# A change to a kernel

A Trainium2 kernel in Tile. Each change is traced through the code before it is run; then its result is given, and at the end why.

## The inputs

From the reference program:

~~~python
D_MODEL = 1024
BATCH = 1
SEQ = 256
DEPTH = 2
GRID_W = 64
CTX_LEN = 256
N_MIXERS = 2
N_ATT_LAYERS = (DEPTH + 1) // 2
N_MLSTM_LAYERS = DEPTH // 2
ATT_HEADS = 8
ATT_KV_HEADS = 2
ATT_GROUP = ATT_HEADS // ATT_KV_HEADS
ATT_HEAD_DIM = D_MODEL // ATT_HEADS
ROPE_PAIRS_PER_AXIS = ATT_HEAD_DIM // 4
ROPE_THETA = 10000.0
Q_BLOCK = 128
MLSTM_HEADS = 4
MLSTM_V_DIM = D_MODEL // MLSTM_HEADS
MLSTM_QK_DIM = MLSTM_V_DIM // 2
MLSTM_CONV_W = 3
MLSTM_CHUNK = 64
D_FF = 2816
N_MOD = 9
DEEPNORM_ALPHA = (2.0 * DEPTH) ** 0.25
DEEPNORM_BETA = (8.0 * DEPTH) ** -0.25
LN_EPS = 1e-5
RMS_EPS = 1e-6
DEPTH_2 = 1
N_HEADS = 8
HEAD_DIM = 64
V_DIM = 2 * HEAD_DIM
QK_WIDTH = N_HEADS * 2 * HEAD_DIM
ATTN_WIDTH = N_HEADS * V_DIM
SUBLN_EPS = 1e-5
LRU_WIDTH = D_MODEL
LRU_BLOCKS = 16
LRU_BLOCK_W = LRU_WIDTH // LRU_BLOCKS
CONV_WIDTH = 4
LRU_C = 8.0
N_GROUPS = 4
EXPERTS_PER_GROUP = 8
N_EXPERTS = N_GROUPS * EXPERTS_PER_GROUP
TOP_K_INNER = 2
EXPERT_FF = 512
ROUTER_BIAS_SCALE = 0.01
def setup_inputs(seed=0):
    out = dict(first_inputs(seed))
    for name, value in second_inputs(seed + 1).items():
        if name != "x":
            out[name + "_2"] = value
    return out
def setup_inputs(seed=0):
    import zlib
    import numpy as np
    out = dict(_drawn_inputs(seed))
    spreads = {}
    factors = {'att_q_gain': 8.0,
     'att_k_gain': 8.0,
     'ml_conv_b': 8.0,
     'ml_norm_g': 8.0,
     'lam_q1_2': 8.0,
     'b_rg_2': 26.897,
     'b_ig_2': 5.445,
     'b_rt_group_2': 15.097,
     'b_rt_expert_2': 9.683,
     'g_ple_2': 6.895}
    for name, (base, spread) in spreads.items():
        noise = np.random.default_rng([zlib.crc32(name.encode()), seed]).standard_normal(out[name].shape)
        drawn = base * np.exp(spread * noise) if base else spread * noise
        out[name] = __import__('jax').numpy.asarray(drawn.astype(out[name].dtype))
    for name, factor in factors.items():
        out[name] = (out[name] * factor).astype(out[name].dtype)
    return out
~~~

## The kernel

This version passes the check below. Parts that the changes do not touch are left out, as marked.

~~~python
import math
from contextlib import ExitStack
import numpy as np
import concourse.bass as bass
import concourse.tile as tile
from concourse import mybir
FP = mybir.dt.float32
FR = mybir.dt.float32r
AF = mybir.ActivationFunctionType
OP = mybir.AluOpType
AX = mybir.AxisListType
D = 1024
NF = 22
ALPHA = 4.0 ** 0.25
LN_EPS = 1e-5
RMS_EPS = 1e-6
# ... lines 17 to 32 stand in the diff
CC = {}
NCC = {}
for _g, _l in (("con", (("ident", 128), ("onesD", 128), ("trif", 128), ("trib", 128))),
               ("rope", (("cos", 256), ("sin", 256))),
               ("con2", (("cmask", 512), ("prio", 8), ("before", 128), ("iota", 64)))):
    _n = 0
    for _name, _w in _l:
# ... lines 40 to 42 left out
class Act:
# ... lines 44 to 46 left out
    def tile(s, i):
        if s.t[i] is None:
            s.t[i] = s.k.slot(s.dt, name=s.name)
        return s.t[i]
    def __call__(s, c, lo=0, hi=None):
        o = (c % s.per) * s.nt
        return s.tile(c // s.per)[:, o + lo:o + (s.nt if hi is None else hi)]
class Split:
    def __init__(s, k, nt, name):
        s.h, s.l = Act(k, nt, FR, name + "h"), Act(k, nt, FR, name + "l")
class Kern:
    def __init__(s, tc, es, a):
        s.tc, s.nc, s.a, s.es = tc, tc.nc, a, es
        s.cst = s.pool(es, "cst", 1)
        s.ps = es.enter_context(tc.tile_pool(name="ps", bufs=8, space=bass.MemoryType.PSUM))
        nc = s.nc
        s.pc = s.cst.tile([128, NPC], FP, name="pc")
        nc.scalar.dma_start(s.pc, a["pc"])
        s.con = {}
        s.load_con("con", s.cst)
        s.ident = s.C("ident")
        s.onesD = s.C("onesD")
# ... lines 69 to 75 stand in the diff
    def load_con(s, g, pool):
        s.con[g] = pool.tile([128, NCC[g]], FP, name=g)
        s.nc.scalar.dma_start(s.con[g], s.a[g])
    def P(s, n):
        return s.pc[:, PC[n][0]:PC[n][1]]
    def pool(s, es, name, bufs, **k):
        return es.enter_context(s.tc.tile_pool(name=name, bufs=bufs, **k))
    def const(s, v):
        if v not in s.eps:
            t = s.cst.tile([128, 1], FP, name=f"k{len(s.eps)}")
            s.nc.gpsimd.memset(t, v)
            s.eps[v] = t
        return s.eps[v]
    def slot(s, dt=FP, n=1024, name="sl"):
        return s.pa.tile([128, 1040], dt, tag="a", name=name)[:, :n]
    def small(s, dt=FP, n=512, name="sm"):
        return s.pb.tile([128, 512], dt, tag="b", name=name)[:, :n]
    def bank(s, name="pb"):
        return s.ps.tile([128, 512], FP, tag="mm", name=name)
    def streams(s, es, units, raw=3, hl=5):
        s.wr = s.pool(es, "wr", raw)
        s.wh = s.pool(es, "wh", hl)
        s.stream, s.pos, s.ready = units, 0, []
    def _issue(s):
        nc = s.nc
        src, n, kind = s.stream[len(s.ready)]
        r = s.slot(n=n, name="araw") if kind == "r" else s.wr.tile([128, 1024], FP, tag="r", name="wraw")[:, :n]
        rv = r.rearrange("p (k c) -> p k c", k=src.shape[1]) if len(src.shape) == 3 else r
        s.tc.keep_in_program_order(nc.sync.dma_start(rv, src))
        if kind == "r":
            s.ready.append(r)
            return
        h = s.wh.tile([128, 1024], FR, tag="h", name="whi")[:, :n]
        l = s.wh.tile([128, 1024], FR, tag="l", name="wlo")[:, :n]
        nc.scalar.copy(h, r)
        nc.vector.tensor_sub(l, r, h.bitcast(FP))
        s.ready.append((h, l))
    def unit(s, w=None):
        while len(s.ready) < min(s.pos + 1 + s.LA, len(s.stream)):
# ... lines 115 to 127 left out
    def split(s, src, h, l):
        s.nc.scalar.copy(h, src)
        s.nc.vector.tensor_sub(l, src, h.bitcast(FP))
    def tproj(s, p, x, K, lo=0, hi=None, u=None):
        h, l = u or s.unit(128)
        for k in range(K):
            ins = s.mm3(p, (h[:, k], l[:, k]), x.h(k, lo, hi), x.l(k, lo, hi), k == 0, k == K - 1)
        return ins
# ... lines 136 to 161 left out
    def ada_steps(s, L, parts):
        nc = s.nc
        n = sum(w for _, w in parts) // 4
        st = {"i": 0}
# ... lines 166 to 176 left out
        def fin():
# ... lines 178 to 183 left out
            for pi, (c0, w) in enumerate(parts):
                gn = w // n
                ch = c0 // 128
                src = pt[:, :n].rearrange("p (t g x) -> p g t x", t=nt, g=4)[:, pi * gn:(pi + 1) * gn, :, 0:2]
# ... lines 188 to 198 left out
        for _ in range(n):
# ... lines 200 to 206 left out
    def coef(s, L, i, shift, scale, name):
# ... lines 208 to 210 left out
        bc = lambda ap: ap.unsqueeze(2).broadcast_to((128, 8, 2))
# ... lines 212 to 232 left out
    def stats(s, z, d):
# ... lines 234 to 241 left out
        sq = s.small(n=256, name="sq")
# ... lines 243 to 246 left out
    def ln_stats(s, z, eps=LN_EPS / ALPHA ** 2):
        nc = s.nc
        V = nc.vector
        mr = s.small(name="mr")
        nc.scalar.activation(mr[:, 0:1], s.SQ[z][:, 511:512], AF.Sqrt)
        pm = s.bank("pm")
        nc.tensor.matmul(pm, s.onesD, s.SQ[z], start=True, stop=True)
# ... lines 254 to 259 left out
        nc.scalar.activation(rs, rs, AF.Sqrt, bias=s.const(eps))
        V.reciprocal(rs, rs)
        return mean, rs
    def ln_apply(s, z, st, co, xo, slack=True, ds=range(8)):
# ... lines 264 to 284 left out
    def outs(s, x, K, nt, gate, last, ln, lo=0, fill=0):
# ... lines 286 to 299 left out
        def half(z, d):
            p = s.bank("py")[:, :256]
            ins = s.tproj(p, x, K, z * 256, z * 256 + 256, us[d - nb])
# ... lines 303 to 313 left out
        ins = half(1, nb)
# ... lines 315 to 322 left out
    def ffn(s, L, f, nt, skew, ln, lo=0, fill=0):
# ... lines 324 to 326 left out
        gate = None
        for part, (k0, kn) in enumerate(PARTS):
# ... lines 329 to 352 left out
            while j < kn:
                pa, pu = s.bank("pa")[:, :nt], s.bank("pu")[:, :nt]
# ... lines 355 to 360 left out
            if part == 0:
                gate = s.gatec(L, 2 + 6 * f, 0.5 / ALPHA, f"gc{L}{f}")
# ... lines 363 to 377 left out
    def load(s, dst, src):
        s.tc.keep_in_program_order(s.nc.sync.dma_start(dst, src))
    def attn(s, gate, ln):
        nc = s.nc
        V, A, G = nc.vector, nc.scalar, nc.gpsimd
# ... lines 383 to 398 left out
        def norms(ps, H):
            ss = s.st.tile([128, 4, 4], FP, tag="ss", name="ss")[:, :len(ps), :H]
            for j, p in enumerate(ps):
                sq = s.small(n=H * 128, name="sq")
# ... lines 403 to 407 left out
        def rope(p, rs, H, t, i, dst):
# ... lines 409 to 411 left out
            bc = lambda ap: ap.unsqueeze(1).broadcast_to((128, H, 128))
# ... lines 413 to 457 left out
        qT, es, pts = {}, {}, {}
        def queries(hd):
            qT[hd] = transposed(lambda t: qn[hd // 4][t // 2][:, t % 2, hd % 4])
        def scores(hd):
            kh, kl = kT[hd // 4]
            qh, ql = qT.pop(hd)
            mx = s.st.tile([128, 2, 4], FP, tag="mx", name="mx")
            ps = [s.bank("psc") for _ in range(3)]
# ... lines 466 to 511 left out
        for _ in q0:
# ... lines 513 to 535 left out
    def gates(s):
        nc = s.nc
        V, A = nc.vector, nc.scalar
# ... lines 539 to 542 left out
        gi, gf, t1, t2 = g36("gi"), g36("gf"), g36("t1"), g36("t2")
# ... lines 544 to 550 left out
        A.activation(t1, t1, AF.Exp, scale=-1.0)
        A.activation(t1, t1, AF.Ln, bias=1.0)
# ... lines 553 to 558 left out
        M = gi
        V.tensor_tensor(F, F, M, OP.add)
        A.activation(F, F, AF.Exp, scale=-1.0)
# ... lines 562 to 567 left out
        for dst, src in ((mrow, M), (Er, F)):
# ... lines 569 to 578 left out
    def mlstm(s, gate, ln):
        nc = s.nc
        V, A, G = nc.vector, nc.scalar, nc.gpsimd
        x = s.x
        cw = s.P("ml_conv_w").rearrange("p (j c) -> p j c", j=3)
        cb = s.P("ml_conv_b")
        def qk(c, nt, h, l):
            p = s.bank("pqk")[:, :nt]
            s.tproj(p, x, 8, 0, nt)
            xs = s.slot(n=1032, name="cx")
# ... lines 589 to 626 left out
        st = {}
        def weights(hd, dr):
            sb, mb = st[hd]
            r = dr * 32 + hd
            M = mb[:, dr * 256:(dr + 1) * 256]
            el = s.small(name="el").rearrange("p (c q) -> p c q", c=2)
            ec = s.small(name="ec").rearrange("p (c q) -> p c q", c=2)
            fc, ft = (0, 1) if dr == 0 else (1, 0)
            for c in range(2):
                A.activation(ec[:, c], M, AF.Exp, scale=-1.0, bias=acol[:, 2 + c, r:r + 1])
            for c in range(2):
                cc = slice(c * 128, c * 128 + 128)
                V.scalar_tensor_tensor(el[:, c, cc], M[:, cc], acol[:, c, r:r + 1], tri[dr], OP.subtract, OP.max)
                A.activation(el[:, c, cc], el[:, c, cc], AF.Exp, scale=-1.0)
            ff = slice(ft * 128, ft * 128 + 128)
            A.activation(el[:, fc, ff], M[:, ff], AF.Exp, scale=-1.0, bias=acol[:, fc, r:r + 1])
            whc = s.small(FR, name="whc")
            wlc = s.small(FR, name="wlc")
            whl = s.small(FR, name="whl")
            wll = s.small(FR, name="wll")
            ecf, elf = ec.rearrange("p c q -> p (c q)"), el.rearrange("p c q -> p (c q)")
            V.scalar_tensor_tensor(ecf, sb[1], sc, ecf, OP.mult, OP.mult)
            s.split(ecf, whc, wlc)
            for q0, q1 in (((0, 256), (384, 512)) if dr == 0 else ((0, 128), (256, 512))):
                V.scalar_tensor_tensor(elf[:, q0:q1], sb[0][:, q0:q1], sc, elf[:, q0:q1], OP.mult, OP.mult)
                s.split(elf[:, q0:q1], whl[:, q0:q1], wll[:, q0:q1])
            st[hd, dr] = whc, wlc, whl, wll
# ... lines 654 to 711 left out
        og = [s.slot(name="og") for _ in range(2)]
# ... lines 713 to 733 left out
        next(go)
        next(go)
        for hd in range(4):
            if hd:
                weights(hd, 1)
            values(hd, 0)
            for _ in range(2):
                next(go, None)
            if hd < 3:
                if hd:
                    scores(hd + 1)
                weights(hd + 1, 0)
            values(hd, 1)
            for _ in range(2):
                next(go, None)
# ... lines 749 to 752 left out
        s.outs(o, 8, 256, gate, True, ln)
    @staticmethod
    def mix_units(a):
        T = lambda c: (a["w2_t"][c], 1024, "w")
        out = [T(c) for c in range(16, 32)]
        out += [T(0), T(8)]
        out += [(a["w2_v"][b, kp], 1024, "w") for b in range(2) for kp in range(4)]
        for hd in range(8):
            if hd < 7:
                out += [T(hd + 1), T(9 + hd)]
            out += [T(32 + hd), T(40 + hd)]
        out += [(a["w_lru"][d], 1024, "w") for d in range(8)] + [(a["w_attn"][d], 1024, "w") for d in range(8)]
        return out + [(a["w_out2"][b, kp], 1024, "w") for b in range(2) for kp in range(4)]
    def mix_coef(s, g, b):
        G = s.nc.gpsimd
        c = s.cst.tile([128, 2, 8], FP, name="cmix")
        G.tensor_tensor(c[:, 0], g, s.P("g_mix"), OP.mult)
        G.tensor_tensor(c[:, 1], b, s.P("g_mix"), OP.mult)
        s.cmix = g, b, c[:, 0], c[:, 1]
    def mix_norm(s, st):
# ... lines 773 to 776 left out
        for d in range(8):
            n = s.h[0](d)
            if st:
                e = nc.gpsimd if d > 5 else nc.vector
                e.tensor_tensor(n, n, st[0], OP.subtract)
                e.tensor_tensor(n, n, st[1], OP.mult)
            sq = s.small(n=256, name="sq")
            nc.scalar.activation(sq, n, AF.Square, scale=g[:, d:d + 1], bias=b[:, d:d + 1])
            nc.tensor.matmul(pq, s.onesD, sq, start=(d == 0), stop=(d == 7))
        rs = s.small(n=256, name="rs2")
        nc.scalar.activation(rs, pq, AF.Sqrt, bias=s.const(RMS_EPS))
        nc.vector.reciprocal(rs, rs)
        s.x = Split(s, 256, "x")
        for d in range(8):
            nc.scalar.activation(xg(d), s.h[0](d), AF.Identity, scale=g2[:, d:d + 1], bias=b2[:, d:d + 1])
            nc.vector.tensor_mul(xg(d), xg(d), rs)
# ... lines 793 to 799 stand in the diff
        x = s.x
        def tp():
            p = s.bank("pz")[:, :256]
            s.tproj(p, x, 8)
            return p
        F = lambda n: Act(s, 256, FP, n)
        t8 = s.small(n=64, name="t8")
        sp, e1, e2, e3, sp4, sp8 = (t8[:, 8 * i:8 * i + 8] for i in range(6))
        lam = s.P("lam")
        A.activation(e1, lam, AF.Abs)
        A.activation(e1, e1, AF.Exp, scale=-1.0)
        V.tensor_scalar_add(e2, e1, 2.0)
        V.reciprocal(e2, e2)
# ... lines 813 to 820 left out
        V.scalar_tensor_tensor(sp, e3, 2.0, sp, OP.mult, OP.add)
        V.tensor_scalar_mul(sp4, sp, 4.0)
        V.tensor_scalar_mul(sp8, sp, -8.0)
        lv = s.small(name="lv")
        lj = lv[:, 256:320]
        lv = lv[:, :256].rearrange("p (i d) -> p i d", i=4)
        s.load(lv, a["lam4"].partition_broadcast(128))
        lm = s.st.tile([128, 4], FP, tag="lm", name="lm")
        for i in range(2):
            V.scalar_tensor_tensor(lj, lv[:, 2 * i], 1.0, lv[:, 2 * i + 1], OP.mult, OP.mult, accum_out=lm[:, i:i + 1])
        A.activation(lm[:, 0:2], lm[:, 0:2], AF.Exp)
# ... lines 832 to 834 left out
        V.tensor_scalar_mul(gsub, s.P("g_subln"), 0.8)
        bd = [s.slot(name="bd").rearrange("p (c w) -> p c w", c=8) for _ in range(2)]
        for i in range(2):
            s.load(bd[i], a["w_gates"][:, i])
        xc, rg, ig, av, gg = F("xc"), F("rg"), F("ig"), F("av"), F("gg")
        hg = Split(s, 256, "hg")
        cw = s.P("w_conv").rearrange("p (j c) -> p j c", j=4)
        cb, br, bi = s.P("b_conv"), s.P("b_rg"), s.P("b_ig")
        for c in range(8):
            p = tp()
            xp = s.small(n=259, name="cx")
            G.memset(xp[:, 0:3], 0.0)
            A.copy(xp[:, 3:], p)
            y = xc(c)
            A.activation(y, p, AF.Identity, bias=cb[:, c:c + 1], scale=cw[:, 3, c:c + 1])
            for j in range(3):
                V.scalar_tensor_tensor(y, xp[:, j:j + 256], cw[:, j, c:c + 1], y, OP.mult, OP.add)
        for c in range(8):
            A.activation(gg(c), tp(), AF.Gelu_apprx_tanh)
        for c in range(8):
# ... lines 855 to 857 left out
            A.activation(rg(c), p[:, :256], AF.Sigmoid, bias=br[:, c:c + 1])
            A.activation(ig(c), p[:, 256:], AF.Sigmoid, bias=bi[:, c:c + 1])
        def lru():
            for c in range(8):
                A.activation(av(c), rg(c), AF.Exp, scale=sp8[:, c:c + 1])
                A.activation(rg(c), rg(c), AF.Tanh, scale=sp4[:, c:c + 1])
                if c % 4 == 3:
                    G.tensor_tensor(ig.tile(c // 4), ig.tile(c // 4), xc.tile(c // 4), OP.mult)
# ... lines 866 to 891 left out
        def scores(hd):
# ... lines 893 to 902 left out
            for t in range(2):
# ... lines 904 to 907 left out
                mx = s.st.tile([128, 2, 2], FP, tag="mx2", name="mx2")
# ... lines 909 to 927 left out
        def values(hd):
# ... lines 929 to 934 left out
            sq = s.small(n=256, name="osq")
            A.activation(sq, po, AF.Square)
            return sq
        def square_sums(hd, sq):
            ss = s.bank("pss")[:, :2]
            for t in range(2):
                nc.tensor.matmul(ss[:, t:t + 1], sq[:, t * 128:(t + 1) * 128], s.const(1.0 / 128), start=True, stop=True)
            V.tensor_copy(ssq[:, 2 * hd:2 * hd + 2], ss)
        def gates(hd):
# ... lines 944 to 946 left out
            if hd % 2 == 0:
                sab[hd // 2] = s.slot(name="sab").rearrange("p (i h t) -> p i h t", h=2, i=2)
            A.copy(sab[hd // 2][:, :, hd % 2], p.rearrange("p (i t) -> p i t", i=2))
        rec = lru()
        queries(0)
        vh = [s.slot(FR, name="vh2") for _ in range(2)]
        vl = [s.slot(FR, name="vl2") for _ in range(2)]
        for b in range(2):
            banks = [(t, s.bank("pv")) for t in range(2)]
            s.nproj(banks, x)
            for t, p in banks:
                s.split(p, vh[t][:, b * 512:(b + 1) * 512], vl[t][:, b * 512:(b + 1) * 512])
            next(rec)
        pthl = []
        for i in range(2):
            sl = s.slot(FR, name="pt")
            pthl.append((sl[:, :512], sl[:, 512:]))
        for hl in pthl:
            for t in hl:
                V.tensor_copy(t[:, 256:384], s.const(0.0).broadcast_to((128, 128)))
        sq = None
        for i in range(9):
# ... lines 969 to 976 left out
            if sq is not None:
                square_sums(i - 2, sq)
            if i:
                sq = values(i - 1)
            for _ in range(2):
                next(rec, None)
        for _ in rec:
            pass
        s.x = x = None
        for t in range(2):
            for b in range(2):
                p = s.bank("ptx")
                for j in range(4):
                    nc.tensor.transpose(p[:, j * 128:(j + 1) * 128], xs(b * 4 + j)[:, t * 128:(t + 1) * 128], s.ident)
                A.copy(x2[t][:, b * 512:(b + 1) * 512], p)
        mix = F("mix")
        for i in range(4):
            A.activation(sab[i], sab[i], AF.Sigmoid)
        for d in range(8):
# ... lines 996 to 1001 stand in the diff
                V.reciprocal(ssq, ssq)
        o = Split(s, 256, "o")
        for hd in range(8):
            pb = s.bank("pb")[:, :256]
            for t in range(2):
                dg = s.small(n=128, name="dg")
                V.tensor_scalar_mul(dg, s.ident, ssq[:, 2 * hd + t:2 * hd + t + 1])
                nc.tensor.matmul(pb[:, t * 128:(t + 1) * 128], s.const(1.0).broadcast_to((128, 128)), dg, start=True, stop=True)
            V.scalar_tensor_tensor(ot(hd), pb, gsub, ot(hd), OP.mult, OP.mult)
            s.split(ot(hd), o.h(hd), o.l(hd))
        mx = Split(s, 256, "mx")
        for d in range(8):
            p = s.bank("pa")[:, :256]
# ... lines 1015 to 1030 stand in the diff
        for pr in pairs:
            for kk in range(4):
                for nm in ("w_e_gate", "w_e_up"):
                    for i in range(2):
                        out.append(a[nm][2 * pr + i].rearrange("(k p) f -> p k f", p=128)[:, 2 * kk:2 * kk + 2])
            for k in range(4):
                for i in range(2):
                    out.append(a["w_e_down"][2 * pr + i, k * 128:(k + 1) * 128, None, :])
# ... lines 1039 to 1117 stand in the diff
            V.tensor_tensor(tmp, vals, bc(mx, n), OP.is_equal)
            V.tensor_tensor(tmp, tmp, s.C("prio")[:, 8 - n:].unsqueeze(1).broadcast_to((128, 2, n)), OP.mult)
            V.tensor_reduce(m1, tmp, AX.X, OP.max)
            V.tensor_tensor(dst, tmp, bc(m1, n), OP.is_equal)
        gl = lg[:, :, 0:4]
# ... lines 1123 to 1148 stand in the diff
        nc.tensor.matmul(pp[:, 32:64], s.C("before"), M[:, 1], start=True, stop=False)
        nc.tensor.matmul(pp[:, 32:64], ones, M[:, 0], start=False, stop=True)
        nc.tensor.matmul(pp[:, 64:96], ones, M[:, 0], start=True, stop=False)
# ... lines 1152 to 1180 stand in the diff
                V.tensor_tensor(oh[:, t], iota.unsqueeze(1).broadcast_to((128, 4, 64)),
                                pm[:, t, 4 * q:4 * q + 4].unsqueeze(2).broadcast_to((128, 4, 64)), OP.is_equal)
            xe = Act(s, 256, FP, "xe")
            for d in range(0, 8, 2):
                p = s.bank("pxe")
                for j in range(2):
                    for t in range(2):
                        dd = slice((d + j) * 128, (d + j + 1) * 128)
# ... lines 1189 to 1195 stand in the diff
                wo = s.small(n=256, name="wo").rearrange("p (t i c) -> p t i c", t=2, i=2)
                for t in range(2):
                    for i in range(2):
                        V.tensor_scalar(wo[:, t, i], iota, pm[:, t, e0 + i:e0 + i + 1], cw[:, t, e0 + i:e0 + i + 1], OP.is_equal, OP.mult)
                    nc.tensor.transpose(pc[:, t * 128:(t + 1) * 128], wo[:, t].rearrange("p i c -> p (i c)"), s.ident)
                cwt = s.small(n=256, name="cwt")
                A.copy(cwt, pc[:, :256])
                pg, pu = s.bank("peg"), s.bank("peu")
                for kk in range(4):
                    for p in (pg, pu):
                        w = [s.munit() for _ in range(2)]
                        for k2 in range(2):
                            k = 2 * kk + k2
                            for i in range(2):
                                c0 = (2 * pr + i) * 64
                                nc.tensor.matmul(p[64 * i:64 * i + 64], xe(k)[:, c0:c0 + 64], w[i][:, k2], start=(k == 0), stop=(k == 7),
                                                 tile_position=(0, 64 * i))
                hh = s.small(name="hh")
                A.activation(hh, pg, AF.Silu)
                V.tensor_mul(hh, hh, pu)
                pt = s.bank("pht")
                for k in range(4):
                    nc.tensor.transpose(pt[:, k * 128:(k + 1) * 128], hh[:, k * 128:(k + 1) * 128], s.ident)
                hT = s.small(name="hT").rearrange("p (k c) -> p k c", k=4)
                A.copy(hT, pt.rearrange("p (k c) -> p k c", k=4))
                py = [s.bank("pey") for _ in range(2)]
                for k in range(4):
                    w = [s.munit() for _ in range(2)]
# ... lines 1224 to 1227 left out
                ye = s.slot(name="ye")
                for b in range(2):
                    A.copy(ye[:, b * 512:(b + 1) * 512], py[b])
                for t in range(2):
                    for b in range(2):
                        pc = s.bank("pyc")
                        bb = slice(b * 512, b * 512 + 512)
                        nc.tensor.matmul(pc, cwt[:, t * 128:(t + 1) * 128], ye[:, bb], start=True, stop=True)
# ... lines 1236 to 1251 stand in the diff
        a = s.a
        return [a["w_pp"][b].rearrange("p (k c) -> p k c", k=2) for b in range(2)] + \
               [a["w_pg"][b, kp].rearrange("p (k c) -> p k c", k=2) for b in range(2) for kp in range(4)]
    def ple_load(s, sl):
        s.pT = sl.rearrange("p (k t) -> p k t", k=2)
        s.load(s.pT, s.a["pT"].rearrange("(k p) t -> p k t", p=128))
    def ple_pre(s):
        nc = s.nc
        late = lambda dt, n: s.slot(dt, name=n) if s.w2 is None else s.w2.tile([128, 1024], dt, tag="w2", name=n)
        s.pp = [late(FP, "pp") for _ in range(2)]
        for b in range(2):
            w = s.munit()
            for t in range(2):
# ... lines 1265 to 1267 left out
                nc.scalar.copy(s.pp[t][:, b * 512:(b + 1) * 512], p)
        s.keep = [t[:, :1] for t in s.pp]
        s.wg = []
        for i in range(8):
            r = s.munit()
            h = s.slot(FR, name="wpgh").rearrange("p (k c) -> p k c", k=2)
            l = late(FR, "wpgl").rearrange("p (k c) -> p k c", k=2)
# ... lines 1275 to 1285 stand in the diff
            p = s.bank("ptt")[:, :256]
            for t in range(2):
# ... lines 1288 to 1294 stand in the diff
                p = s.bank("pgate")
                bb = slice(b * 512, b * 512 + 512)
                s.nproj([(t, p)], x, s.wg[4 * b:4 * b + 4])
                sg = s.small(name="sg")
                A.activation(sg, p, AF.Sigmoid, scale=ss[:, t:t + 1])
                V.tensor_mul(sg, sg, s.pp[t][:, bb])
                V.tensor_add(x2[t][:, bb], x2[t][:, bb], sg)
                A.activation(sg, x2[t][:, bb], AF.Square, accum_out=s2[:, t, b:b + 1])
            V.tensor_tensor(s2[:, t, 0:1], s2[:, t, 0:1], s2[:, t, 1:2], OP.add)
            A.activation(s2[:, t, 0:1], s2[:, t, 0:1], AF.Sqrt, bias=s.const(RMS_EPS), scale=1.0 / D)
            V.reciprocal(s2[:, t, 0:1], s2[:, t, 0:1])
            V.scalar_tensor_tensor(x2[t], x2[t], s2[:, t, 0:1], gf, OP.mult, OP.mult)
            nc.sync.dma_start(out[t * 128:(t + 1) * 128], x2[t])
# ... lines 1308 to 1310 left out
def body(tc, a, stages, dbg=None):
    nc = tc.nc
    with ExitStack() as es:
        s = Kern(tc, es, a)
        s.st = s.pool(es, "st", 4)
        s.pa = s.pool(es, "pa", NA)
        s.pb = s.pool(es, "pb", NB)
        run = lambda n: n in stages
        first, rest = ada_plan()
        u = []
        if run("f00"):
# ... lines 1322 to 1328 left out
            fu = iter(fu)
            def take(n):
                for _ in range(min(n, len(needs))):
                    if needs.pop(0):
                        u.append(next(fu))
            gs = s.ffn_units(a, 0, 0)
            for i, g in enumerate(gs):
# ... lines 1336 to 1340 left out
        units = {"att": s.attn_units, "ml": s.mlstm_units, "mix": s.mix_units}
# ... lines 1342 to 1347 left out
        ew = es.enter_context(ExitStack())
        s.streams(ew, u)
# ... lines 1350 to 1354 left out
        if run("f00"):
            s.ada_setup()
            s.one0 = s.cst.tile([128, 8, 2], FP, name="one0")
            for q, (L, p) in enumerate(first):
# ... lines 1359 to 1361 left out
                dd = slice(2 * q, 2 * q + 2)
# ... lines 1363 to 1365 left out
        def norm(L, i, co, nt, hout=True, lo=0):
            st = {}
            def ln(z, stt, ds=range(8)):
                if z is None:
# ... lines 1370 to 1374 left out
                if 7 in ds and (hout or z == 0):
                    s.later.append(lambda: s.ln_affine(z, L, i, nc.gpsimd))
            return ln
        if run("f00"):
# ... lines 1379 to 1381 left out
        if run("att"):
            s.attn(s.gatec(0, 5, 1 / ALPHA, "ga"), norm(0, 1, lambda: (s.m(0, 6), s.m(0, 7)), 512))
        if run("f01"):
            s.ffn(0, 1, 512, True, norm(0, 2, lambda: (s.m(1, 0), s.m(1, 1)), 512))
        if run("f10"):
            s.ffn(1, 0, 512, True, norm(1, 0, lambda: (s.m(1, 3), s.m(1, 4)), 512, hout=False))
        if run("ml"):
            s.mlstm(s.gatec(1, 5, 1 / ALPHA, "gm"), norm(1, 1, lambda: (s.m(1, 6), s.m(1, 7)), 256))
        if run("f11"):
            def fin(z, stt):
                if z is None:
# ... lines 1393 to 1395 left out
            s.ffn(1, 1, 256, False, fin)
        if run("mix") or run("moe") or run("out"):
            if stages[0] == "mix":
                nc.sync.dma_start(s.h[0].tile(0).rearrange("p (k t) -> p k t", t=256), h0[:, 0:4, :256])
                nc.sync.dma_start(s.h[0].tile(1).rearrange("p (k t) -> p k t", t=256), h0[:, 4:8, :256])
            s.con["con2"] = s.slot(n=NCC["con2"], name="con2")
            s.load(s.con["con2"], a["con2"])
# ... lines 1403 to 1432 stand in the diff
                s.ple(x2, a["out"])
            elif dbg is not None:
                for t in range(2):
                    nc.sync.dma_start(dbg[t * 128:(t + 1) * 128], x2[t])
        elif dbg is not None:
            s.do_later()
            for z in range(1 if "ml" in stages else 2):
# ... lines 1440 to 1442 left out
def cols(v):
    v = np.asarray(v).reshape(-1, 8, 128)
    return v.transpose(2, 0, 1).reshape(128, -1)
def constants():
    c = {g: np.zeros((128, n), np.float32) for g, n in NCC.items()}
    put = lambda n, v: c[CC[n][0]].__setitem__((slice(None), slice(*CC[n][1:])), v)
    put("ident", np.eye(128))
    put("onesD", np.full((128, 128), 1.0 / D))
# ... lines 1451 to 1457 left out
    put("cos", lay(cos))
    put("sin", lay(sin))
    i = np.arange(128)
    put("trif", np.where(i[:, None] <= i[None, :], 0.0, 3e38))
    put("trib", np.where(i[:, None] >= i[None, :], 0.0, 3e38))
    k = np.arange(256)
    msk = np.stack([np.where(k[None] <= (t * 128 + i)[:, None], 3e38, np.finfo(np.float32).min) for t in range(2)], 1)
    put("cmask", msk.reshape(128, 512))
    put("prio", np.arange(8, 0, -1.0)[None])
    put("before", i[:, None] < i[None, :])
    put("iota", np.arange(64.0)[None])
    return c
def prep(inp):
    g = {k: np.asarray(v) for k, v in inp.items()}
    o = {}
    o["h0"] = np.ascontiguousarray(np.concatenate([g["x"][0].T, g["ctx"][0].T], 1))
    pc = np.zeros((128, NPC), np.float32)
    put = lambda n, v: pc.__setitem__((slice(None), slice(*PC[n])), v)
    put("c", cols(g["c"]))
    put("cc", cols(g["c_ctx"]))
    put("ada_b", cols(g["ada_b"].reshape(2, 9 * D)))
    put("ln_g", cols(g["ln_g"]))
    put("ln_b", cols(g["ln_b"]))
    put("ml_conv_w", cols(g["ml_conv_w"]))
    put("ml_conv_b", cols(g["ml_conv_b"]))
    put("ml_norm_g", cols(g["ml_norm_g"]))
    put("g_mix", cols(g["g_mix_2"]))
    put("w_conv", cols(g["w_conv_2"]))
    put("b_conv", cols(g["b_conv_2"]))
    put("lam", cols(g["lru_lambda_2"]))
# ... lines 1488 to 1493 stand in the diff
        pc[r * 32:r * 32 + 4, PC["gate_b"][0]] = gb[i]
    o["pc"] = pc
    o.update(constants())
    o["ada_w"] = g["ada_w"]
    st = lambda w: np.ascontiguousarray(w.reshape(w.shape[0] // 128, 128, -1, 128).transpose(2, 1, 0, 3).reshape(w.shape[1] // 128, 128, -1))
    mv = lambda w: np.ascontiguousarray(w.reshape(4, 2, 128, -1, 512).transpose(3, 0, 2, 1, 4).reshape(w.shape[1] // 512, 4, 128, 1024))
    o["ffn_in"] = np.stack([np.stack([st(g["ffn_w_in"][L, f]) for f in range(2)]) for L in range(2)])
# ... lines 1501 to 1507 left out
    for r, i in enumerate((0, 2, 1, 3)):
# ... lines 1509 to 1514 left out
    o["w_lru"], o["w_attn"] = st(g["w_lru_br_2"][0]), st(g["w_attn_br_2"][0])
    o["w_out2"] = mv(g["w_out_2"][0])
    bd = np.zeros((128, 2, 8, 128), np.float32)
    for i, n in enumerate(("w_rg_2", "w_ig_2")):
        for c in range(8):
            for z in range(2):
# ... lines 1521 to 1527 stand in the diff
    for n in ("w_e_gate", "w_e_up", "w_e_down"):
        o[n] = g[n + "_2"][0]
    o["pT"] = np.ascontiguousarray(g["p_2"][0, 0].T)
    o["w_pg"] = mv(g["w_ple_gate_2"][0])
    o["w_pp"] = np.ascontiguousarray(g["w_ple_proj_2"][0].reshape(2, 128, 2, 512).transpose(2, 1, 0, 3).reshape(2, 128, 1024))
    sw = lambda v: v.reshape(2, 2, 32)[:, ::-1].reshape(128)
# ... lines 1534 to 1536 left out
STAGES = ("f00", "att", "f01", "f10", "ml", "f11", "mix", "moe", "out")
def kernel(**inputs):
# ... lines 1539 to 1542 left out
    a = {n[3:]: nc.dram_tensor(n, v.shape, mybir.dt.from_np(v.dtype), kind="ExternalInput").ap() for n, v in arrays.items()}
    a["out"] = nc.dram_tensor("out_0", (256, D), FP, kind="ExternalOutput").ap()
# ... lines 1545 to 1547 left out
    return r.results[0]["out_0"].reshape(1, 256, D)
~~~

## The check

Each version is built for the chip and then run in the instruction-level simulator with its race detector on. The run must end, and the outputs must be finite and agree with the reference within bounds. A version can fail by a data race, a semaphore race, a deadlock, NaN or inf, wrong values, a read of memory that it has not written, or a refusal by the build. The simulator fills memory that was never written with NaN and refuses most reads of bytes that still belong to an earlier tile. Tile gives a tile its slot at its first write; tiles of one tag take their slots in the order in which the code first writes them, while other ready work may be reordered; a deadlock over slots is found when the kernel is built.

## Change 1, to the kernel above

~~~diff
--- before.py
+++ after.py
@@ -17,16 +17,16 @@
 PARTS = ((0, 8), (8, 7), (15, 7))
 NA, NB, NW2 = 28, 14, 12
 FILL, FILLP = 2, 5
-LAM = 26
-MG = 10
-PL = 16
+NE = 14
+LAM = NE + NW2 - 1
+PL = 14
 NQ = 4
 SK, SP = 3, 2
 PC = {}
 _n = 0
 for _name, _w in (("c", 8), ("cc", 8), ("ada_b", 144), ("ln_g", 48), ("ln_b", 48), ("ml_conv_w", 24),
                   ("ml_conv_b", 8), ("ml_norm_g", 8), ("g_mix", 8), ("w_conv", 32), ("b_conv", 8), ("lam", 8),
-                  ("b_rg", 8), ("b_ig", 8), ("gate_b", 1), ("g_subln", 1), ("g_ple", 8)):
+                  ("b_rg", 8), ("b_ig", 8), ("gate_b", 1), ("g_subln", 1), ("g_ple", 8), ("g_moe", 8)):
     PC[_name] = (_n, _n + _w)
     _n += _w
 NPC = _n
@@ -69,7 +69,7 @@
         s.eps = {}
         s.LA = 3
         s.later = []
-        s.mgates, s.keep = [], []
+        s.keep = []
     def C(s, n):
         g, i, j = CC[n]
         return s.con[g][:, i:j]
@@ -793,7 +793,7 @@
             s.split(xg(d), s.x.h(d), s.x.l(d))
         for d in range(8):
             nc.scalar.activation(s.h[0](d), s.h[0](d), AF.Identity, scale=g[:, d:d + 1], bias=b[:, d:d + 1])
-    def mixer(s, xs, x2):
+    def mixer(s, xs, x2, rt):
         nc = s.nc
         a = s.a
         V, G, A = nc.vector, nc.gpsimd, nc.scalar
@@ -996,6 +996,8 @@
             p = s.bank("pl")[:, :256]
             s.tproj(p, hg, 8)
             V.tensor_mul(mix(d), sab[d // 2][:, 1, d % 2], p)
+            if d > 1:
+                s.missue()
             if d == 0:
                 square_sums(7, sq)
                 A.activation(ssq, ssq, AF.Sqrt, bias=s.const(1e-5))
@@ -1015,16 +1017,23 @@
             s.tproj(p, o, 8)
             sga = sab[d // 2][:, 0, d % 2]
             V.tensor_mul(sga, sga, p)
-            ins = G.tensor_tensor(mix(d), mix(d), sga, OP.add)
+            G.tensor_tensor(mix(d), mix(d), sga, OP.add)
             s.split(mix(d), mx.h(d), mx.l(d))
-            if d == 4:
-                s.mgates = [ins]
+            if d > 1:
+                s.missue()
+        next(rt)
         for b in range(2):
             banks = [(t, s.bank("pw")) for t in range(2)]
             s.nproj(banks, mx)
             for t, p in banks:
                 bb = slice(b * 512, b * 512 + 512)
                 V.tensor_add(x2[t][:, bb], x2[t][:, bb], p)
+            if b == 0:
+                s.missue(NE - 12)
+            else:
+                mx = None
+                s.end_streams()
+            next(rt)
     @staticmethod
     def moe_units(a, pairs):
         out = []
@@ -1039,79 +1048,58 @@
         return out
     def mstream(s, units, la):
         s.mun, s.mready, s.mpos, s.mla = units, [], 0, la
-    def missue(s, gate=None):
-        n = len(s.mready)
-        if n == len(s.mun):
-            return
-        src = s.mun[n]
-        ar = s.w2 is None or s.mla < 3 or n % 2 == 0 and n < 24 * 16 or n > 24 * 16 + 1
-        if ar:
-            t = s.slot(name="mw")
-        else:
-            t = s.w2.tile([128, 1024], FP, tag="w2", name="mw2")
-        v = t.rearrange("p (k c) -> p k c", k=src.shape[1])
-        ins = nc_dma = s.nc.sync.dma_start(v, src)
-        s.tc.keep_in_program_order(ins)
-        if ar:
-            g = s.mgates[0 if n < 2 * MG else -1] if s.mgates else None
-            if g is not None:
-                s.tc.add_manual_dep(ins.ins, g.ins.name,
-                                    mybir.DependencyInfo(mybir.DependencyClass.NoSync, mybir.DependencyReason.DATA), reason="gate")
-        s.mready.append(v)
+    def missue(s, n=1):
+        for src, pool in s.mun[len(s.mready):len(s.mready) + n]:
+            t = s.slot(name="mw") if pool == "a" else s.w2.tile([128, 1024], FP, tag="w2", name="mw2")
+            v = t.rearrange("p (k c) -> p k c", k=src.shape[1])
+            s.load(v, src)
+            s.mready.append(v)
     def munit(s):
-        while len(s.mready) < min(s.mpos + 1 + s.mla, len(s.mun)):
-            s.missue()
+        s.missue(s.mpos + 1 + s.mla - len(s.mready))
         u = s.mready[s.mpos]
         s.mready[s.mpos] = None
         s.mpos += 1
         return u
-    def rms_scale(s, x, name):
-        nc = s.nc
-        ss = s.st.tile([128, 2], FP, tag=name, name=name)
-        for t in range(2):
-            sq = s.slot(name="sqn")
-            nc.scalar.activation(sq, x[t], AF.Square, accum_out=ss[:, t:t + 1])
-        nc.scalar.activation(ss, ss, AF.Sqrt, bias=s.const(RMS_EPS), scale=1.0 / D)
-        nc.vector.reciprocal(ss, ss)
-        return ss
     def route(s, x2):
         nc = s.nc
         a = s.a
         V, G, A = nc.vector, nc.gpsimd, nc.scalar
         bc = lambda ap, n: ap.unsqueeze(2).broadcast_to((128, 2, n))
-        gmo = s.slot(name="gmo")
-        s.load(gmo, a["g_moe"].partition_broadcast(128))
         wr = s.slot(n=836, name="wrt")
         wrt = wr[:, :288].rearrange("p (k e) -> p k e", e=36)
         brt = wr[:, 288:324]
         s.load(wrt, a["w_rt"])
         s.ple_load(wr[:, 324:])
         s.load(brt, a["b_rt"].partition_broadcast(128))
-        ss = s.rms_scale(x2, "mss")
-        tn = [s.slot(name="tn") for _ in range(2)]
-        th = [s.slot(FR, name="th") for _ in range(2)]
-        tl = [s.slot(FR, name="tl") for _ in range(2)]
+        G.tensor_tensor(wrt, wrt, s.P("g_moe").unsqueeze(2).broadcast_to((128, 8, 36)), OP.mult)
+        sq2 = s.st.tile([128, 2, 2], FP, tag="sq2", name="sq2")
         tT = Act(s, 256, FP, "tT")
-        for t in range(2):
-            V.scalar_tensor_tensor(tn[t], x2[t], ss[:, t:t + 1], gmo, OP.mult, OP.mult)
-        for d in range(0, 8, 2):
-            p = s.bank("ptt")
-            for j in range(2):
-                for t in range(2):
-                    nc.tensor.transpose(p[:, j * 256 + t * 128:j * 256 + t * 128 + 128],
-                                        tn[t][:, (d + j) * 128:(d + j + 1) * 128], s.ident)
-            ins = A.copy(tT.tile(d // 4)[:, (d % 4) * 256:(d % 4) * 256 + 512], p)
-        s.mgates.append(ins)
-        for t in range(2):
-            s.split(tn[t], th[t], tl[t])
-        pl = s.bank("plg")
+        pl = s.ps.tile([128, 512], FP, tag="mm", name="plg")
+        yield
+        for b in range(2):
+            for t in range(2):
+                A.activation(s.small(name="sqn"), x2[t][:, b * 512:(b + 1) * 512], AF.Square, accum_out=sq2[:, t, b:b + 1])
+            for d in range(4 * b, 4 * b + 4, 2):
+                p = s.bank("ptt")
+                for j in range(2):
+                    for t in range(2):
+                        nc.tensor.transpose(p[:, j * 256 + t * 128:j * 256 + t * 128 + 128],
+                                            x2[t][:, (d + j) * 128:(d + j + 1) * 128], s.ident)
+                V.tensor_copy(tT.tile(d // 4)[:, (d % 4) * 256:(d % 4) * 256 + 512], p)
+            if b == 0:
+                yield
         for t in range(2):
             for k in range(8):
                 nc.tensor.matmul(pl[:, t * 36:(t + 1) * 36], tT(k)[:, t * 128:(t + 1) * 128], wrt[:, k], start=(k == 0), stop=(k == 7))
+        ss = s.st.tile([128, 2], FP, tag="mss", name="mss")
+        V.tensor_tensor(ss, sq2[:, :, 0], sq2[:, :, 1], OP.add)
+        A.activation(ss, ss, AF.Sqrt, bias=s.const(RMS_EPS), scale=1.0 / D)
+        V.reciprocal(ss, ss)
         T = lambda n, w=8: s.rt.tile([128, 2, w], FP, name=n)
         M, cw, pm = T("M", 32), T("cw", 32), T("pm", 32)
         lg = T("lg", 36)
-        V.tensor_tensor(lg, pl[:, :72].rearrange("p (t e) -> p t e", t=2), brt.unsqueeze(1).broadcast_to((128, 2, 36)), OP.add)
+        for t in range(2):
+            V.scalar_tensor_tensor(lg[:, t], pl[:, t * 36:(t + 1) * 36], ss[:, t:t + 1], brt, OP.mult, OP.add)
         one2 = lambda n: s.rt.tile([128, 2], FP, name=n)
         m1, gx, gw, t1, t2, w1, w2 = (one2(n) for n in ("rm1", "gx", "gw", "rt1", "rt2", "w1", "w2"))
         def first(vals, mx, n, dst, tmp):
@@ -1123,26 +1111,18 @@
         og, o1, o2, tm, fs, eg = T("og", 4), T("o1"), T("o2"), T("tm"), T("fs"), T("eg", 4)
         V.tensor_reduce(gx, gl, AX.X, OP.max)
         first(gl, gx, 4, og, tm[:, :, :4])
-        V.tensor_tensor(eg, gl, bc(gx, 4), OP.subtract)
-        A.activation(eg, eg, AF.Exp)
-        V.tensor_reduce(gw, eg, AX.X, OP.add)
-        V.reciprocal(gw, gw)
-        for g in range(4):
-            fg = lg[:, :, 4 + 8 * g:12 + 8 * g]
-            if g == 0:
-                V.tensor_tensor(fs, fg, bc(og[:, :, 0], 8), OP.mult)
-            else:
-                V.tensor_tensor(tm, fg, bc(og[:, :, g], 8), OP.mult)
-                V.tensor_tensor(fs, fs, tm, OP.add)
+        f4 = T("f4", 32).rearrange("p t (g e) -> p t g e", e=8)
+        ob = og.unsqueeze(3).broadcast_to((128, 2, 4, 8))
+        V.tensor_tensor(f4, lg[:, :, 4:].rearrange("p t (g e) -> p t g e", e=8), ob, OP.mult)
+        V.tensor_reduce(fs, f4.rearrange("p t g e -> p t e g"), AX.X, OP.add)
         V.tensor_reduce(t1, fs, AX.X, OP.max)
         first(fs, t1, 8, o1, tm)
         V.scalar_tensor_tensor(fs, o1, -3e38, fs, OP.mult, OP.add)
         V.tensor_reduce(t2, fs, AX.X, OP.max)
         first(fs, t2, 8, o2, tm)
         V.tensor_tensor(tm, o1, o2, OP.add)
-        for g in range(4):
-            gg = slice(8 * g, 8 * g + 8)
-            V.tensor_tensor(M[:, :, gg], tm, bc(og[:, :, g], 8), OP.mult)
+        eb = lambda ap: ap.unsqueeze(2).broadcast_to((128, 2, 4, 8))
+        V.tensor_tensor(M.rearrange("p t (g e) -> p t g e", e=8), eb(tm), ob, OP.mult)
         pp = s.bank("ppos")
         ones = s.const(1.0).broadcast_to((128, 128))
         nc.tensor.matmul(pp[:, 0:32], s.C("before"), M[:, 0], start=True, stop=True)
@@ -1152,29 +1132,40 @@
         nc.tensor.matmul(pp[:, 64:96], ones, M[:, 1], start=False, stop=True)
         V.scalar_tensor_tensor(pm, pp[:, 0:64].rearrange("p (t e) -> p t e", t=2), 1.0, M, OP.add, OP.mult)
         V.tensor_scalar_add(pm, pm, -1.0)
-        V.tensor_sub(t2, t2, t1)
-        A.activation(t2, t2, AF.Exp)
-        V.tensor_scalar_add(w1, t2, 1.0)
-        V.reciprocal(w1, w1)
-        V.tensor_mul(w1, w1, gw)
-        V.tensor_mul(w2, w1, t2)
-        V.tensor_tensor(o1, o1, bc(w1, 8), OP.mult)
-        V.tensor_tensor(o2, o2, bc(w2, 8), OP.mult)
-        V.tensor_tensor(o1, o1, o2, OP.add)
-        for g in range(4):
-            V.tensor_tensor(cw[:, :, 8 * g:8 * g + 8], o1, bc(og[:, :, g], 8), OP.mult)
-        mc = s.rt.tile([128, 4], FP, name="mc")
-        ni = s.rt.tile([128, 1], mybir.dt.int32, name="ni")
-        V.tensor_reduce(mc[:, 0:1], pp[:, 64:96], AX.X, OP.max)
-        for i in range(3):
-            V.tensor_scalar(mc[:, i + 1:i + 2], mc[:, 0:1], 64.0 * (i + 1), None, OP.is_gt)
-        V.tensor_reduce(mc[:, 0:1], mc[:, 1:4], AX.X, OP.add)
-        V.tensor_copy(ni, mc[:, 0:1])
-        return th, tl, pm, cw, ni
-    def rounds(s, x2, th, tl, pm, cw, mid=None):
+        th = [s.slot(FR, name="th") for _ in range(2)]
+        tl = [s.slot(FR, name="tl") for _ in range(2)]
+        for t in range(2):
+            A.activation(th[t], x2[t], AF.Copy, scale=ss[:, t:t + 1])
+            V.scalar_tensor_tensor(tl[t], x2[t], ss[:, t:t + 1], th[t].bitcast(FP), OP.mult, OP.subtract)
+        def weights():
+            V.tensor_tensor(eg, gl, bc(gx, 4), OP.subtract)
+            A.activation(eg, eg, AF.Exp)
+            V.tensor_reduce(gw, eg, AX.X, OP.add)
+            V.reciprocal(gw, gw)
+            V.tensor_sub(t2, t2, t1)
+            A.activation(t2, t2, AF.Exp)
+            V.tensor_scalar_add(w1, t2, 1.0)
+            V.reciprocal(w1, w1)
+            V.tensor_mul(w1, w1, gw)
+            V.tensor_mul(w2, w1, t2)
+            V.tensor_tensor(o1, o1, bc(w1, 8), OP.mult)
+            V.tensor_tensor(o2, o2, bc(w2, 8), OP.mult)
+            V.tensor_tensor(o1, o1, o2, OP.add)
+            V.tensor_tensor(cw.rearrange("p t (g e) -> p t g e", e=8), eb(o1), ob, OP.mult)
+            mc = s.rt.tile([128, 4], FP, name="mc")
+            ni = s.rt.tile([128, 1], mybir.dt.int32, name="ni")
+            V.tensor_reduce(mc[:, 0:1], pp[:, 64:96], AX.X, OP.max)
+            for i in range(3):
+                V.tensor_scalar(mc[:, i + 1:i + 2], mc[:, 0:1], 64.0 * (i + 1), None, OP.is_gt)
+            V.tensor_reduce(mc[:, 0:1], mc[:, 1:4], AX.X, OP.add)
+            V.tensor_copy(ni, mc[:, 0:1])
+            return ni
+        s.routed = th, tl, pm, cw, weights
+        yield
+    def rounds(s, x2, th, tl, pm, cw, early=None, mid=None):
         nc = s.nc
         V, G, A = nc.vector, nc.gpsimd, nc.scalar
-        iota = s.C("iota")
+        iota, gm = s.C("iota"), s.P("g_moe")
         for q in range(8):
             oh = s.small(FR, name="oh").rearrange("p (t e c) -> p t e c", t=2, e=4)
             for t in range(2):
@@ -1189,7 +1180,10 @@
                         ohf = oh[:, t].rearrange("p e c -> p (e c)")
                         nc.tensor.matmul(p[:, j * 256:(j + 1) * 256], th[t][:, dd], ohf, start=(t == 0), stop=False)
                         nc.tensor.matmul(p[:, j * 256:(j + 1) * 256], tl[t][:, dd], ohf, start=False, stop=(t == 1))
-                A.copy(xe.tile(d // 4)[:, (d % 4) * 256:(d % 4) * 256 + 512], p)
+                for j in range(2):
+                    A.activation(xe(d + j), p[:, j * 256:(j + 1) * 256], AF.Copy, scale=gm[:, d + j:d + j + 1])
+            if early and q == 0:
+                early()
             for pr in range(2):
                 e0 = 4 * q + 2 * pr
                 pc = s.bank("pcw")
@@ -1236,16 +1230,18 @@
                         V.tensor_add(x2[t][:, bb], x2[t][:, bb], pc)
                 if mid:
                     mid(2 * q + pr)
-    def moe(s, x2, ple=None):
-        nc = s.nc
-        th, tl, pm, cw, ni = s.route(x2)
-        s.rounds(x2, th, tl, pm, cw, ple)
-        n = nc.values_load(ni[0:1, 0:1], min_val=0, max_val=3)
-        with s.tc.For_i(0, n, 1):
+    def moe(s, x2, mid=None):
+        nc = s.nc
+        th, tl, pm, cw, weights = s.routed
+        r = {}
+        def early():
+            ni = weights()
+            r["n"] = nc.values_load(ni[0:1, 0:1], min_val=0, max_val=3)
+        s.rounds(x2, th, tl, pm, cw, early, mid)
+        with s.tc.For_i(0, r["n"], 1):
             for v in s.keep:
                 nc.gpsimd.tensor_copy(v, v)
-            s.mgates = []
-            s.mstream(s.moe_units(s.a, range(16)), 2)
+            s.mstream([(u, "a") for u in s.moe_units(s.a, range(16))], 2)
             nc.vector.tensor_scalar_add(pm, pm, -64.0)
             s.rounds(x2, th, tl, pm, cw)
     def ple_units(s):
@@ -1275,11 +1271,13 @@
             s.split(r, h, l)
             s.wg.append((h, l))
             s.keep += [h[:, 0, :1], l[:, 0, :1]]
+        s.gf = s.slot(name="gf")
+        s.load(s.gf, s.a["g_final"].partition_broadcast(128))
+        s.keep.append(s.gf[:, :1])
     def ple(s, x2, out):
         nc = s.nc
         V, G, A = nc.vector, nc.gpsimd, nc.scalar
-        gf = s.slot(name="gf")
-        s.load(gf, s.a["g_final"].partition_broadcast(128))
+        gf = s.gf
         x = Split(s, 256, "x3")
         gp = s.P("g_ple")
         for d in range(8):
@@ -1288,7 +1286,11 @@
                 nc.tensor.transpose(p[:, t * 128:t * 128 + 128], x2[t][:, d * 128:(d + 1) * 128], s.ident)
             A.activation(x.h(d), p, AF.Copy, scale=gp[:, d:d + 1])
             V.scalar_tensor_tensor(x.l(d), p, gp[:, d:d + 1], x.h(d).bitcast(FP), OP.mult, OP.subtract)
-        ss = s.rms_scale(x2, "pss1")
+        ss = s.st.tile([128, 2], FP, tag="pss1", name="pss1")
+        for t in range(2):
+            A.activation(s.slot(name="sqn"), x2[t], AF.Square, accum_out=ss[:, t:t + 1])
+        A.activation(ss, ss, AF.Sqrt, bias=s.const(RMS_EPS), scale=1.0 / D)
+        V.reciprocal(ss, ss)
         s2 = s.st.tile([128, 2, 2], FP, tag="s2", name="s2")
         for t in range(2):
             for b in range(2):
@@ -1403,30 +1405,38 @@
             x2 = [s.slot(name="x2") for _ in range(2)]
             s.rt = s.pool(es, "rt", 1, side="right")
             s.w2 = None
+            pu = [(u, "a") for u in s.ple_units()] if run("out") else []
+            un = [(u, "a" if i % (NE + NW2) < NE or i >= 24 * PL else "w")
+                  for i, u in enumerate(s.moe_units(a, range(16)))] if run("moe") else []
+            un[24 * PL:24 * PL] = pu
+            s.mstream(un if run("moe") else pu, LAM if run("moe") else 3)
+            def end_streams():
+                ew.close()
+                if run("moe"):
+                    s.w2 = s.pool(es, "w2", NW2)
+            s.end_streams = end_streams
+            rt = s.route(x2)
             if run("mix"):
                 if stages[0] == "mix":
                     s.mix_coef(s.const(1.0).broadcast_to((128, 8)), s.const(0.0).broadcast_to((128, 8)))
                     s.mix_norm(None)
-                s.mixer(s.h[0], x2)
+                s.mixer(s.h[0], x2, rt if run("moe") else iter(range(9)))
                 s.h = None
             else:
                 for t in range(2):
                     nc.sync.dma_start(x2[t], a["x2in"][t * 128:(t + 1) * 128])
-            ew.close()
+                end_streams()
+                if run("moe"):
+                    for _ in range(3):
+                        next(rt)
             if run("moe"):
-                s.w2 = s.pool(es, "w2", NW2)
-                un = s.moe_units(a, range(16))
-                if run("out"):
-                    un[24 * PL:24 * PL] = s.ple_units()
-                s.mstream(un, LAM)
                 def mid(pr):
-                    if not run("out"):
-                        return
-                    if pr == PL - 1:
+                    if pr == PL - 3:
+                        s.mla = 7
+                    if pr == PL - 1 and run("out"):
                         s.ple_pre()
                 s.moe(x2, mid)
             elif run("out"):
-                s.mstream(s.ple_units(), 3)
                 s.ple_load(s.slot(n=512, name="pT"))
                 s.ple_pre()
             if run("out"):
@@ -1488,6 +1498,7 @@
     put("b_rg", cols(g["b_rg_2"].reshape(-1)))
     put("b_ig", cols(g["b_ig_2"].reshape(-1)))
     put("g_ple", cols(g["g_ple_2"]))
+    put("g_moe", cols(g["g_moe_2"]))
     put("g_subln", g["g_subln_2"].reshape(128, 1))
     gb = g["ml_gate_b"].reshape(4, 4)
     for r, i in enumerate((0, 2, 1, 3)):
@@ -1521,7 +1532,7 @@
                 bd[z * 64:z * 64 + 64, i, c, z * 64:z * 64 + 64] = g[n][0, 2 * c + z]
     o["w_gates"] = bd
     o["lam4"] = np.stack([g[n][0] for n in ("lam_q1_2", "lam_k1_2", "lam_q2_2", "lam_k2_2")])
-    o["g_moe"], o["g_final"] = g["g_moe_2"][0], g["g_final_2"]
+    o["g_final"] = g["g_final_2"]
     wr = np.concatenate([g["w_rt_group_2"][0], g["w_rt_expert_2"][0].transpose(1, 0, 2).reshape(D, 32)], 1)
     o["w_rt"] = np.ascontiguousarray(wr.reshape(8, 128, 36).transpose(1, 0, 2))
     o["b_rt"] = np.concatenate([g["b_rt_group_2"][0], g["b_rt_expert_2"][0].reshape(32)])
~~~

### Trace

1. The diff in order.
   - Constants: `NE = 14`, `LAM` = 14+12-1 = 25, `PL = 14`; `PC` gains `g_moe`, 8 columns (32 bytes).
   - `mgates` goes; only `keep` stays.
   - `mixer` takes `rt`, calls `missue` in two d loops, runs `next(rt)` three times and closes the streams (tag "a", pools wr, wh, w2).
   - `missue`/`munit`: units carry a pool letter; the manual dependency goes.
   - `rms_scale` goes; `route` becomes a generator (tags a, b, mm; pools st, rt; new `sq2`, `f4`).
   - `rounds`: `xe` scaled by `gm`, plus an `early` call.
   - `moe`: the count is loaded early.
   - `ple_pre` loads `gf`; `ple` has its own square sum.
   - `body`: units and streams set up before the mixer; `mla = 7` at pair 11.
   - `prep`: `g_moe` moves into `pc`.

2. Generator trips. `route` yields after the loads, after b = 0, and after `s.routed = ...`. The mixer calls `next(rt)` after the pa loop, then once per b: three calls for three yields. On the second, `x2[t][:, 0:512]` has been added and transposes d = 0..3 read columns 0..511; on the third, d = 4..7 read 512..1023. Every column of `sq2` and both tiles of `tT` are written before `ss` and the logits read them. Closed.

3. Does `missue` reach "w" units before `s.w2` exists? d = 2..7 gives 6 in each loop, 12 in all; `s.missue(NE - 12)` adds 2. Units 0..13 satisfy `i % 26 < 14`, so all are "a". Unit 14 comes at the first `munit`, with n = 0+1+25-14 = 12, after `end_streams` opened w2. Closed.

4. Tag "a" in the mixer, 28 slots. In the pl loop: x2 2, con2 1, hg 4, sab 4, ot 2, mix 2 and 6 prefetches make 21. Start of the pa loop: x2 2, con2 1, sab 4, o 4, mix 2, mx 2, prefetches 6 make 21 once hg and ot are released. At d = 4: 2+1+2+4+1+4+8 = 22. At the end: 2+1+1+4+1+4+12 = 25. Then o ends; wr 1, two more prefetches and tT 2 give 2+1+4+14+1+2 = 24. All below 28, so no sync DMA waits on a slot freed only by a stream load behind it.

5. Tag "a" and w2 in `rounds`. `w = [s.munit() for _ in range(2)]` issues unit k+26 while unit k is not yet consumed, so 27 units are live: 15 "a" or 13 "w". Is 13 over 12 slots a deadlock? The DMA of k+26 waits for the matmuls on k and k+1; those need DMAs already ahead of it on the sync queue, and write PSUM only. They finish and free the slot. For "a": x2 2, con2 1, wr 1, th and tl 4, xe 2, units 15 = 25, and ye makes 26. Closed.

6. Switch to the tail. `mid(11)` runs at position 288 with about 314 units issued, and sets `mla = 7`. Then n is negative, for example 288+1+7-314 = -18, and `mun[314:296]` is empty. Issue resumes near position 307. At position 335 it reaches unit 342, inside the ten PLE units inserted at 24*14 = 336. After pair 13 the position is 336, so `ple_pre` pops exactly those ten. w2 then holds pp 2 and wpgl 8, 10 of 12; every "w" unit lies below 336 and is consumed. "a" in pairs 14 and 15: x2 2, con2 1, th/tl 4, xe 2, wpgh 8, gf 1, units 9 = 27; when ye is written only 7 units remain, giving 26. It fits by one.

7. The repeat loop uses `mstream(..., 2)` with "a" units: 2+1+4+2+8+1 plus 4 units and ye is 23. `gf` is carried by `s.keep.append(s.gf[:, :1])`. `early` is absent there, so `cw` is not rebuilt. Closed.

8. Algebra of moving g_moe. `wrt` is multiplied on GpSimd, SBUF only, by `s.P("g_moe")`. `cols` gives pc[p,k] = g[k*128+p], matching `w_rt` as reshape(8,128,36).transpose(1,0,2). The logits are `pl*ss + brt`, one PSUM input on VectorE, within the Trainium skill's PSUM rule. th+tl is x2*ss without g; `xe(d + j)` has features on partitions and gets `gm[:, d + j]` on both 256-column halves. Same product, rounded differently. `AF.Copy` with a [128,1] scale into float32r is the form `ple` uses. Is any half of the pxe bank left unread? j = 0, 1 covers 512. Closed.

9. The 4-D views. `f4`, `ob`, `eb(tm)` are the partition dimension plus three free dimensions (t, g, e). The Trainium skill's DVE scalar-operand page gives `tensor_tensor` three 3-D patterns; the three free dimensions fit if partitions are counted apart, as its SBUF page suggests with its separate channel count. `og.unsqueeze(3)` has steps 4, 1, 0. The reduce over "p t e g" sums g, where three of four terms are zero, so `fs` is the chosen group's logits. `M` and `cw` are fully covered by 4 groups of 8.

10. Deferred `weights()`. It reads `gl`, `gx`, `t1`, `t2`, `o1`, `o2`, `og` and `pp[:, 64:96]`. After the route, only `weights` writes `t2`, `o1` and `o2`; `fs` was the one masked by -3e38, not `lg`. `cw` is written at q = 0 before `wo` reads it. `pp` keeps one bank while four pxe banks come: at most 5 of 8 for these. `ni` is loaded after its `tensor_copy`, and `r["n"]` is set before `For_i`. Whether a held count survives the rounds depends on register handling not printed; nothing shown rewrites it.

11. PSUM groups in `pl` (t = 0, then t = 1) and in `pp` run one after another, so a later start clears only bits of finished groups. `plg` takes a bank only at its first matmul, after the ptt copies. Closed.

12. Pools. `ew.close()` comes after the last `nproj(banks, mx)` is traced; w2 (48 KiB) replaces wr and wh (3*4 + 10*4 = 52 KiB). `rt` sits on the right side. Growth is `f4` 256 bytes, `sq2` some 128, pc 32; the full total cannot be formed since ada and other constant tiles are left out.

13. Removed parts. The `mgates` edges were NoSync ordering only; slot and data order come from Tile. `a["g_moe"]` had one printed reader, now gone. `gf` is loaded whole before its use in `ple`; `pss1` repeats the removed helper's arithmetic. `pT` stays in wr[:, 324:836], 512 columns, untouched by the `wrt` product on columns 0..287.

14. Weighing: no fault was found. The riskiest new access is the prefetch into tag "a" while mixer tiles live, closed by the 25-of-28 count and by `s.missue(NE - 12)` stopping at unit 13. Remaining doubt lies in unprinted space totals and the early count. Forecast: the version should pass.

Verdict before the run: it passes the check (chance of passing: 82 in 100).

### Result

The version passed the check.

## Why change 1 passed

A near version deadlocked:

~~~text
DeadlockException: Deadlock detected!
Tile mw2_18474 (needed by I-18475, InstDMACopy from kernel.py::379) is waiting for a slot of tag 'w2' of pool 'w2' (bufs=12); all of that tag's slots are held by mw2_18386, mw2_18388, mw2_18390, mw2_18392, mw2_18398, mw2_18406, mw2_18414, mw2_18422, mw2_18430, mw2_18438, mw2_18446, mw2_18466.
If the tiles on a line above must be live at the same time, raise bufs= for their tag or give some of them another tag.
  line 1558, in kernel: with tile.TileContext(nc) as tc:
~~~

From that version to this one:

~~~diff
--- before.py
+++ after.py
@@ -18,6 +18,6 @@
 NA, NB, NW2 = 28, 14, 12
 FILL, FILLP = 2, 5
-LAM = 26
-NE = 16
+NE = 14
+LAM = NE + NW2 - 1
 PL = 14
 NQ = 4
@@ -1030,5 +1030,5 @@
                 V.tensor_add(x2[t][:, bb], x2[t][:, bb], p)
             if b == 0:
-                s.missue(4)
+                s.missue(NE - 12)
             else:
                 mx = None
@@ -1407,5 +1407,5 @@
             s.w2 = None
             pu = [(u, "a") for u in s.ple_units()] if run("out") else []
-            un = [(u, "a" if i < NE or i >= NE + NW2 and (i - NE) % 2 or i >= 24 * PL else "w")
+            un = [(u, "a" if i % (NE + NW2) < NE or i >= 24 * PL else "w")
                   for i, u in enumerate(s.moe_units(a, range(16)))] if run("moe") else []
             un[24 * PL:24 * PL] = pu
@@ -1432,9 +1432,7 @@
             if run("moe"):
                 def mid(pr):
-                    if not run("out"):
-                        return
                     if pr == PL - 3:
                         s.mla = 7
-                    if pr == PL - 1:
+                    if pr == PL - 1 and run("out"):
                         s.ple_pre()
                 s.moe(x2, mid)
~~~

The easiest place to break was the wait at the end of each expert pair in `rounds`. Tag order puts the first write of `ye` behind every earlier "a" prefetch, and those DMAs keep program order with the "w" DMAs. The combine's `pyc` banks, which need `ye`, come before the next pair's `peg` banks. So all units issued by then, up to the last "a" one, must fit without help from the next pair.

With `LAM = NE + NW2 - 1` = 25, exactly 25 units are pending there until `s.mla` drops to 7 after pair 11. The period-26 rule `i % (NE + NW2) < NE` gives any 25 consecutive units at most 12 "w", and `NW2` is 12. After the first pair, units 24 to 48 hold 11.

The near version had `LAM = 26` and alternating pools: units 24 to 49 held 15 "w". Its message fits. Counted from the printed spacings, the holders are likely units 24 to 27, the even units 28 to 40, and 42; the waiting `mw2_18474` is unit 44. Units 24 onward are freed only by the second pair, which waits for `ye`, which waits behind "a" units 45, 47 and 49, queued after 44. The rule comes from Tile's tag order and the code; the message names the tag and holders, not the cycle.

The trace in hindsight. The forecast was right, but step 14 placed the risk in the mixer's prefetch; the sharp limit was at the pair boundary. Step 5 counted 27 pending units and 13 "w" correctly, but closed the wait with matmuls that "write PSUM only" and never followed `ye` and `pyc`, so its reason is incomplete. Its "ye makes 26" is one too many: when `ye` is written 25 units are pending, at most 14 of them "a", which makes 25 slots. Step 6 is false in "288+1+7-314 = -18": after position 287 the issued count is 313, so n is -17; the slice is still empty. Step 9's operand dimensions, step 10's held count and step 12's unformed space total rested partly on guesses or left-out lines; the pass settles them for the check.

To carry over. When a prefetch depth or the split of prefetched units between slot pools changes, count the units pending at each point where another tile of the same tag must be written before consumption resumes. Where the prefetch DMAs keep program order, each pool's share of the units up to the last one of that tag must fit there without the next group's releases.
